# A change to a kernel

A Trainium2 kernel in Tile for eight cores. Each change is traced through the code before it is run; then its result is given, and at the end why.

## The inputs

From the reference program:

~~~python
D_MODEL = 1024
BATCH = 1
SEQ = 256
DEPTH = 1
HEAD_DIM = 64
N_Q_HEADS = D_MODEL // HEAD_DIM
N_KV_HEADS = N_Q_HEADS // 4
Q_PER_KV = N_Q_HEADS // N_KV_HEADS
ATTN_WIDTH = N_Q_HEADS * HEAD_DIM
KV_WIDTH = N_KV_HEADS * HEAD_DIM
WINDOW = 128
ATTN_BLOCK = 128
ROPE_THETA = 10000.0
CONV_WIDTH = D_MODEL
CONV_KERNEL = 3
N_BRANCH = 2
IN_WIDTH = ATTN_WIDTH + 2 * KV_WIDTH + 3 * CONV_WIDTH + N_BRANCH * D_MODEL
N_EXPERTS = 32
TOP_K = 4
D_FF = D_MODEL
SWIGLU_LIMIT = 7.0
SWIGLU_ALPHA = 1.702
MOE_BLOCK = 128
RMS_EPS = 1e-5
kernel_name = "hybrid_swa_shortconv_moe_block"
_drawn_inputs = setup_float32
def setup_float32(seed: int = 0) -> dict:
    key = jax.random.key(0)
    ks = jax.random.split(key, 20)
    f32 = jnp.float32
    nrm = lambda k, shape, s: jax.random.normal(k, shape, f32) * s
    L = DEPTH
    return {
        "x": nrm(ks[0], (BATCH, SEQ, D_MODEL), 1.0),
        "g_mix": 1.0 + nrm(ks[1], (L, D_MODEL), 0.02),
        "w_in": nrm(ks[2], (L, D_MODEL, IN_WIDTH), D_MODEL ** -0.5),
        "b_in": nrm(ks[3], (L, IN_WIDTH), 0.02),
        "sinks": nrm(ks[4], (L, N_Q_HEADS), 0.5),
        "w_conv": nrm(ks[5], (L, CONV_KERNEL, CONV_WIDTH), CONV_KERNEL ** -0.5),
        "w_attn_o": nrm(ks[6], (L, ATTN_WIDTH, D_MODEL), ATTN_WIDTH ** -0.5),
        "w_conv_o": nrm(ks[7], (L, CONV_WIDTH, D_MODEL), CONV_WIDTH ** -0.5),
        "w_out": nrm(ks[8], (L, D_MODEL, D_MODEL), D_MODEL ** -0.5),
        "g_ffn": 1.0 + nrm(ks[9], (L, D_MODEL), 0.02),
        "w_router": nrm(ks[10], (L, D_MODEL, N_EXPERTS), D_MODEL ** -0.5),
        "b_router": nrm(ks[11], (L, N_EXPERTS), 0.01),
        "w_gate": nrm(ks[12], (L, N_EXPERTS, D_MODEL, D_FF), D_MODEL ** -0.5),
        "b_gate": nrm(ks[13], (L, N_EXPERTS, D_FF), 0.02),
        "w_up": nrm(ks[14], (L, N_EXPERTS, D_MODEL, D_FF), D_MODEL ** -0.5),
        "b_up": nrm(ks[15], (L, N_EXPERTS, D_FF), 0.02),
        "w_down": nrm(ks[16], (L, N_EXPERTS, D_FF, D_MODEL), D_FF ** -0.5),
        "b_down": nrm(ks[17], (L, N_EXPERTS, D_MODEL), 0.02),
        "g_final": 1.0 + nrm(ks[18], (D_MODEL,), 0.02),
    }
def setup_float32(seed=0):
    import zlib
    import numpy as np
    out = dict(_drawn_inputs(seed))
    spreads = {}
    factors = {'sinks': 4.911, 'b_gate': 6.776, 'b_up': 8.0, 'b_down': 6.53, 'g_final': 2.902}
    for name, (base, spread) in spreads.items():
        noise = np.random.default_rng([zlib.crc32(name.encode()), seed]).standard_normal(out[name].shape)
        drawn = base * np.exp(spread * noise) if base else spread * noise
        out[name] = __import__('jax').numpy.asarray(drawn.astype(out[name].dtype))
    for name, factor in factors.items():
        out[name] = (out[name] * factor).astype(out[name].dtype)
    return out
def setup_inputs():
    return {k: jnp.asarray(v).astype(jnp.bfloat16) for k, v in setup_float32(0).items()}
~~~

## The kernel

This version passes the check below. Parts that the changes do not touch are left out, as marked.

~~~python
import math
import ml_dtypes
import numpy as np
from concourse import bass, mybir
from concourse.replica_groups import get_hbm_peer
ALL = ("core_a", "core_b", "hbm")
GROUPS = [list(range(8))]
BF = mybir.dt.bfloat16
F32 = mybir.dt.float32
OP = mybir.AluOpType
ACT = mybir.ActivationFunctionType
AX = mybir.AxisListType
CAP = 64
MORE = 256 - CAP
NWARM = 18
NCH = 4
CW = 1024 // NCH
def input_shard_spec():
    return {
        "sinks": (None, ALL),
        "w_conv": (None, None, ALL),
        "w_attn_o": (None, None, ALL),
        "w_conv_o": (None, None, ALL),
        "w_out": (None, None, ALL),
        "w_router": (None, ALL, None),
        "w_gate": (None, ALL, None, None),
        "b_gate": (None, ALL, None),
        "w_up": (None, ALL, None, None),
        "b_up": (None, ALL, None),
        "w_down": (None, ALL, None, None),
        "b_down": (None, ALL, None),
    }
def rope_tables():
    inv = 10000.0 ** (-np.arange(32, dtype=np.float32) / 32)
    ang = np.arange(256, dtype=np.float32)[None, :] * inv[:, None].astype(np.float32)
    return np.concatenate([np.cos(ang), np.sin(ang)], axis=1).astype(ml_dtypes.bfloat16)
def kernel(tc, ins, outs):
    nc = tc.nc
    sync = mybir.DependencyInfo(mybir.DependencyClass.Sync, mybir.DependencyReason.DATA)
    pid_s = nc.sync.partition_id()
    pid_v = nc.vector.partition_id()
    kvh = pid_s // 2
    with (
        tc.sbuf_pool(name="wts", bufs=1) as wp,
        tc.sbuf_pool(name="cst", bufs=1) as cp,
# ... lines 46 to 48 left out
    ):
        n_ps = [0]
        def psum(shape, dt=F32):
            n_ps[0] += 1
            return pp.tile(shape, dt, name=f"ps{n_ps[0]}", tag="ps")
        x = ap.tile([128, 2, 1024], BF, name="x", tag="x4")
        nc.sync.dma_start(out=x[:, 0, :], in_=ins["x"][0, 0:128, :])
        nc.scalar.dma_start(out=x[:, 1, :], in_=ins["x"][0, 128:256, :])
        gT = cp.tile([128, 8], BF, name="gT")
        nc.scalar.dma_start(out=gT[:], in_=ins["g_mix"][0].rearrange("(p o) -> p o", p=128))
        w_in = ins["w_in"][0].rearrange("(p o) f -> p o f", o=8)
        b_in = ins["b_in"]
        def slot(name, shape, dt, tag):
            return wp.tile(shape, dt, name=name, tag=tag)
        mrk = cp.tile([1, 2], F32, name="mrk")
        half_s = (pid_s % 2) * 4
        pair_s = pid_s // 2
        def wseg(off, dst, n=256):
            nc.sync.dma_start(out=dst, in_=w_in[:, bass.ds(half_s, 4), bass.ds(off, n)])
            return dst
        s0 = slot("wqcc", [128, 2, 4, 256], BF, "w_gate30")
        s1 = slot("wcxcb", [128, 2, 4, 256], BF, "w_gate31")
        s2 = slot("wgagc", [128, 2, 4, 256], BF, "w_gate32")
        s3 = slot("wkv", [128, 4, 192], BF, "w_gate33")
        wq = wseg(pair_s * 256, s0[:, 0])
        wk0 = wseg(pair_s * 64 + 1024, s3[:, :, 64:128], 64)
        wv = wseg(pair_s * 64 + 1280, s3[:, :, 128:192], 64)
        tab32 = cp.tile([32, 512], BF, name="tab32")
        nc.scalar.dma_start(out=tab32[:], in_=nc.inline_tensor(rope_tables(), name="rope")[:, :])
        wcc = wseg(pair_s * 256 + 2560, s0[:, 1])
        wcx = wseg(pair_s * 256 + 3584, s1[:, 0])
        wcb = wseg(pair_s * 256 + 1536, s1[:, 1])
        wga = wseg(pair_s * 256 + 4608, s2[:, 0])
        wgc = wseg(pair_s * 256 + 5632, s2[:, 1])
        snk = cp.tile([1, 2], BF, name="snk")
        nc.sync.dma_start(out=snk[:], in_=ins["sinks"][0].unsqueeze(0))
        wc3 = cp.tile([3, 128], BF, name="wc3")
        nc.sync.dma_start(out=wc3[:], in_=ins["w_conv"][0])
        s4 = slot("waoco", [128, 2, 8, 128], BF, "w_up30")
        wao, wco = s4[:, 0], s4[:, 1]
        nc.sync.dma_start(out=wco, in_=ins["w_conv_o"][0].rearrange("(p o) f -> p o f", p=128))
        nc.sync.dma_start(out=wao, in_=ins["w_attn_o"][0].rearrange("(p o) f -> p o f", p=128))
        wou = wp.tile([128, 8, 128], BF, name="wou")
        nc.sync.dma_start(out=wou[:], in_=ins["w_out"][0].rearrange("(p o) f -> p o f", p=128))
        one = cp.tile([128, 128], F32, name="one")
        nc.vector.memset(one[:], 1.0)
        mhalf = cp.tile([128, 2], F32, name="mhalf")
        nc.vector.memset(mhalf[:], -0.5)
        onesb = cp.tile([128, 256], BF, name="onesb")
        nc.vector.memset(onesb[:], 1.0)
        zero = cp.tile([128, 128], F32, name="zero")
        nc.vector.memset(zero[:], 0.0)
        warm = cp.tile([128, 512], BF, name="warm")
        nc.vector.memset(warm[:], 0.0)
        atl = cp.tile([128, 2], F32, name="atl")
        nc.scalar.activation(atl[:], mhalf[:], ACT.Exp)
        ident = cp.tile([128, 128], BF, name="ident")
        nc.gpsimd.affine_select(ident[:], one[:], pattern=[[-1, 128]], compare_op=OP.is_equal, fill=0.0, base=0, channel_multiplier=1)
        mask = cp.tile([128, 2, 128], BF, name="mask")
        nc.gpsimd.affine_select(mask[:, 0, :], zero[:], pattern=[[1, 128]], compare_op=OP.is_ge, fill=-1e9, base=-1, channel_multiplier=-1)
        nc.gpsimd.affine_select(mask[:, 1, :], zero[:], pattern=[[-1, 128]], compare_op=OP.is_ge, fill=-1e9, base=0, channel_multiplier=1)
        ltri = cp.tile([128, 128], BF, name="ltri")
        nc.gpsimd.affine_select(ltri[:], one[:], pattern=[[1, 128]], compare_op=OP.is_ge, fill=0.0, base=-1, channel_multiplier=-1)
        iot = cp.tile([128, CAP], F32, name="iot")
        nc.gpsimd.iota(iot[:], pattern=[[1, CAP]], base=0, channel_multiplier=0, allow_small_or_imprecise_dtypes=True)
        i32c = cp.tile([128, 32], F32, name="i32c")
        last_iota = nc.gpsimd.iota(i32c[:], pattern=[[1, 32]], base=0, channel_multiplier=0, allow_small_or_imprecise_dtypes=True)
        for st in ("e1", "e2", "c", "o"):
            tc.hold_ready_signals(GROUPS, last_iota.ins, stream=st)
        def keep_warm(n, after=()):
            pw_ = psum([128, 512])
            for _ in range(n):
                w_ = nc.tensor.matmul(pw_[:], warm[:, 0:128], warm[:], start=True, stop=True)
                for i in after:
                    tc.add_manual_dep(w_.ins, i.ins.name, sync, reason="keep warm")
        keep_warm(NWARM)
        sel4 = cp.tile([32, 4, 32], BF, name="sel4")
        nc.vector.tensor_copy(sel4[:], ident[0:32, 0:32].unsqueeze(1).to_broadcast([32, 4, 32]))
        pst0 = psum([128, 512])
        nc.tensor.matmul(pst0[:], sel4[:].rearrange("p a b -> p (a b)"), tab32[:], start=True, stop=True)
        tab = cp.tile([128, 512], BF, name="tab")
        nc.scalar.activation(tab[:], pst0[:], ACT.Copy)
        cos, sin = tab[:, 0:256], tab[:, 256:512]
        ss1 = ap.tile([128, 2], F32, name="ss1")
        junk = slot("junk", [128, 1024], BF, "w_gate22")
        junkv = slot("junkv", [128, 1024], BF, "w_gate23")
        nc.scalar.activation(junk[:], x[:, 0, :], ACT.Square, accum_out=ss1[:, 0:1])
        nc.vector.scalar_tensor_tensor(junkv[:], x[:, 1, :], 1.0, x[:, 1, :], OP.mult, OP.mult, accum_out=ss1[:, 1:2])
        ms1 = ap.tile([128, 2], F32, name="ms1")
        rs1 = ap.tile([128, 2], F32, name="rs1")
        half_v = (pid_v % 2) * 4
        gTf = cp.tile([128, 4], F32, name="gTf")
        nc.vector.tensor_copy(gTf[:], gT[:, bass.ds(half_v, 4)])
        hn = slot("hn", [128, 2, 4, 128], BF, "w_gate20")
        hT = slot("hT", [128, 4, 256], BF, "w_up31")
        nc.vector.tensor_scalar(ms1[:], ss1[:], 1.0 / 1024.0, 1e-5, OP.mult, OP.add)
        pw1 = nc.gpsimd.tensor_tensor(rs1[:], ms1[:], mhalf[:], OP.pow)
        pid_g = nc.gpsimd.partition_id()
        kva = pid_g // 2
        brow = cp.tile([7, 128], BF, name="brow")
        bv = cp.tile([1, 64], BF, name="bv")
        with tc.issue_after(pw1.ins):
            nc.gpsimd.dma_start(out=brow[0:1, :], in_=b_in[:, bass.ds(pid_g * 128, 128)])
            nc.gpsimd.dma_start(out=brow[1:2, 0:64], in_=b_in[:, bass.ds(kva * 64 + 1024, 64)])
            nc.gpsimd.dma_start(out=brow[1:2, 64:128], in_=b_in[:, bass.ds(kva * 64 + 1024, 64)])
            nc.gpsimd.dma_start(
                out=brow[2:7, :],
                in_=b_in[:, 1536:].rearrange("a (s f) -> (a s) f", f=1024)[:, bass.ds(pid_g * 128, 128)],
            )
            nc.gpsimd.dma_start(out=bv[:], in_=b_in[:, bass.ds(kva * 64 + 1280, 64)])
        for t in range(2):
            nc.vector.tensor_scalar(
                hn[:, t].rearrange("k o p -> k p o"),
                x[:, t, :].rearrange("k (p o) -> k p o", o=8)[:, :, bass.ds(half_v, 4)],
                rs1[:, t : t + 1],
                None,
                OP.mult,
            )
            ps = psum([128, 4, 128], BF)
            for o in range(4):
                nc.tensor.transpose(ps[:, o, :], hn[:, t, o, :], ident[:])
            tt = slice(t * 128, (t + 1) * 128)
            if t == 0:
                nc.vector.tensor_tensor(hT[:, :, tt], ps[:], gTf[:].unsqueeze(2).to_broadcast([128, 4, 128]), OP.mult)
            else:
                for o in range(4):
                    nc.scalar.activation(hT[:, o, tt], ps[:, o, :], ACT.Copy, scale=gTf[:, o : o + 1])
        stream = []
        small = []
        nosync = mybir.DependencyInfo(mybir.DependencyClass.NoSync, mybir.DependencyReason.DATA)
        def bulk(t, src, after=(), split_last=False):
            n = src.shape[1] // 2
            parts = [slice(0, n), slice(n, 2 * n)]
            if split_last:
                cuts = [0, 2, 4, 5, 6, 8]
                parts = [slice(a, b) for a, b in zip(cuts, cuts[1:])]
            for part in parts:
                d = nc.sync.dma_start(out=t[:, part], in_=src[:, part])
                if part.start % n:
                    continue
                for w in after:
                    tc.add_manual_dep(d.ins, w.ins.name, nosync, reason="slot order")
                if len(stream) >= 4:
                    tc.add_manual_dep(d.ins, stream[-4].ins.name, sync, reason="pace")
                stream.append(d)
                if len(stream) % 2 and len(stream) > 4 and small:
                    dst, src2 = small.pop(0)
                    nc.sync.dma_start(out=dst, in_=src2)
        wg, wu, wd = {}, {}, {}
        def load_gate_up(e, nm, dst, after=()):
            src = ins[nm][0, e].rearrange("(p o) f -> p o f", p=128)
            for h in range(4):
                t = slot(f"{nm}{e}{h}", [128, 2, 1024], BF, f"{nm}{e}{h}")
                bulk(t, src[:, 2 * h : 2 * h + 2, :], after)
                dst[e, h] = t
        def load_down(c):
            for e in range(4):
                t = slot(f"w_down{e}{c}", [128, 8, CW], BF, f"{('w_gate', 'w_up')[c % 2]}{c // 2}{e}")
                src = ins["w_down"][0, e].rearrange("(f p) d -> p f d", p=128)[:, :, c * CW : (c + 1) * CW]
                bulk(t, src, split_last=(c == NCH - 1 and e == 3))
                wd[e, c] = t
        gfw = cp.tile([1, 1024], BF, name="gfw")
        gfo = cp.tile([1, 128], BF, name="gfo")
        wr = cp.tile([128, 32], BF, name="wr")
        brt = cp.tile([16, 32], BF, name="brt")
        bgr = cp.tile([32, 2, 128], BF, name="bgr")
        bdn = cp.tile([4, 1024], BF, name="bdn")
        gfr = cp.tile([1, 1024], BF, name="gfr")
        small += [
            (gfw[:], ins["g_ffn"][:]),
            (gfo[:], ins["g_ffn"][:, bass.ds(pid_s * 128, 128)]),
            (wr[:], ins["w_router"][0]),
            (brt[:], ins["b_router"][0].partition_broadcast(16)),
            (bgr[:, 0, :], ins["b_gate"][0].rearrange("e (f m) -> (e f) m", m=128)),
            (bgr[:, 1, :], ins["b_up"][0].rearrange("e (f m) -> (e f) m", m=128)),
            (bdn[:], ins["b_down"][0]),
            (gfr[:], ins["g_final"][:].unsqueeze(0)),
        ]
        for e in range(2):
            load_gate_up(e, "w_gate", wg)
            load_gate_up(e, "w_up", wu)
        def exchange(name, every, mine, **pat):
            with tc.collective(replica_groups=GROUPS, shared_outs=[every], sems=1, stream=name) as cc:
                (recv,) = cc.sems
                inc = cc.remote_dma_broadcast_einops(every, mine, remote_sem=recv, **pat)
                cc.wait_inc(recv, inc, acquire=[every])
        pid_t = nc.tensor.partition_id()
        own_t = (pid_t % 2) * 128
        peer_t = 128 - own_t
        nc.vector.tensor_copy(s3[:, :, 0:64], wk0)
        selkk = cp.tile([64, 128], BF, name="selkk")
        for j in range(2):
            nc.vector.tensor_copy(selkk[:, 64 * j : 64 * j + 64], ident[0:64, 0:64])
        snd = slot("snd", [128, 7, 256], BF, "w_up33")
        rcv = slot("rcv", [128, 7, 256], BF, "w_up32")
        n_ev = [0]
        def peer_part(k, w, dyn=True):
            ps = psum([128, 256])
            for o in range(4):
                nc.tensor.matmul(ps[:], w[:, o, bass.ds(peer_t, 128)] if dyn else w[:, o, :], hT[:, o, :], start=(o == 0), stop=(o == 3))
            n_ev[0] += 1
            if n_ev[0] % 2:
                nc.scalar.activation(snd[:, k, :], ps[:], ACT.Copy)
            else:
                nc.vector.tensor_copy(snd[:, k, :], ps[:])
        def send(name, ks):
            sl = slice(ks[0], ks[-1] + 1)
            with tc.collective(replica_groups=GROUPS, shared_outs=[rcv[:, sl]], sems=1, stream=name) as cc:
                for arm in tc.SwitchCoreId([mybir.EngineType.Pool], n=128):
                    p = get_hbm_peer(arm.pa)
                    cc.remote_dma(
                        rcv[:, sl], snd[:, sl], remote_sem=cc.sems[0], pid=p.peer_pid, routing_id=p.peer_routing_id, dma_engine_mask=p.peer_dma_mask
                    )
                cc.wait_inc(cc.sems[0], bin(p.peer_dma_mask).count("1"), acquire=[rcv[:, sl]])
        peer_part(0, wq)
        peer_part(1, s3[:, :, 64:192], dyn=False)
        send("e1", [0, 1])
        for k, w in ((2, wcc), (3, wcx), (4, wcb), (5, wga), (6, wgc)):
            peer_part(k, w)
        send("e2", [2, 3, 4, 5, 6])
        mark = nc.gpsimd.memset(mrk[:], 0.0)
        tc.keep_in_program_order(mark)
        for st in ("mg", "lg", "x2", "pk", "rn"):
            tc.hold_ready_signals(GROUPS, mark.ins, stream=st)
        psb0 = psum([128, 8], BF)
        nc.tensor.transpose(psb0[:, 0:7], brow[:], ident[0:7, 0:7])
        bc = cp.tile([128, 7], F32, name="bc")
        nc.vector.tensor_copy(bc[:], psb0[:, 0:7])
        bch = cp.tile([128, 2], F32, name="bch")
        nc.vector.tensor_scalar(bch[:], bc[:, 5:7], 0.5, None, OP.mult)
        def proj(w, k):
            ps = psum([128, 256])
            for o in range(4):
                nc.tensor.matmul(ps[:], w[:, o, bass.ds(own_t, 128)], hT[:, o, :], start=(o == 0), stop=False)
            nc.tensor.matmul(ps[:], ident[:], rcv[:, k, :], start=False, stop=True)
            return ps
        def proj_k():
            ps = psum([128, 256])
            for o in range(4):
                nc.tensor.matmul(ps[:], s3[:, o, 0:128], hT[:, o, :], start=(o == 0), stop=False)
            nc.tensor.matmul(ps[:], selkk[:], rcv[0:64, 1, :], start=False, stop=True)
            return ps
        rot = cp.tile([128, 2, 2, 32], BF, name="rot")
        idv = ident[:].rearrange("p (h j d) -> p h j d", h=2, j=2)
        nc.vector.tensor_scalar(rot[:, :, 0, :], idv[:, :, 1, :], -1.0, None, OP.mult)
        nc.vector.tensor_copy(rot[:, :, 1, :], idv[:, :, 0, :])
        rot = rot[:].rearrange("p h j d -> p (h j d)")
        qk = []
        qkp = slot("qkp", [128, 4, 256], BF, "w_gate21")
        rpp = slot("rpp", [128, 4, 256], F32, "w_gate22")
        for j in range(2):
            ps = proj_k() if j else proj(wq, 0)
            raw, r = qkp[:, 2 * j], qkp[:, 2 * j + 1]
            a, b = rpp[:, 2 * j], rpp[:, 2 * j + 1]
            nc.scalar.activation(raw, ps[:], ACT.Identity, bias=bc[:, j : j + 1])
            pr = psum([128, 256])
            nc.tensor.matmul(pr[:], rot, raw, start=True, stop=True)
            nc.vector.scalar_tensor_tensor(a, ps[:], bc[:, j : j + 1], cos, OP.add, OP.mult)
            nc.vector.tensor_tensor(b, pr[:], sin, OP.mult)
# ... lines 308 to 310 left out
        v = ap.tile([128, 2, 64], BF, name="v")
        psv = psum([128, 2, 64])
        for t in range(2):
            tt = slice(t * 128, (t + 1) * 128)
            for o in range(4):
                nc.tensor.matmul(psv[:, t, :], hT[:, o, tt], s3[:, o, 128:192], start=(o == 0), stop=False)
            nc.tensor.matmul(psv[:, t, :], rcv[64:128, 1, tt], ident[64:128, 64:128], start=False, stop=False)
            nc.tensor.matmul(psv[:, t, :], onesb[0:1, 0:128], bv[:], start=False, stop=True)
        nc.scalar.activation(v[:], psv[:], ACT.Copy)
        pw = psum([128, 4], BF)
        nc.tensor.transpose(pw[:, 0:3], wc3[:], ident[0:3, 0:3])
        wcv = cp.tile([128, 3], F32, name="wcv")
        nc.vector.tensor_copy(wcv[:], pw[:, 0:3])
        sk = cp.tile([128, 2], F32, name="sk")
        psk = psum([128, 2])
        nc.tensor.matmul(psk[:], onesb[0:1, 0:128], snk[:], start=True, stop=True)
        nc.vector.tensor_copy(sk[:], psk[:])
        cvp = slot("cvp", [128, 4, 256], F32, "w_up21")
        cc_sb = cvp[:, 0]
        psc = proj(wcc, 2)
        nc.scalar.activation(cc_sb, psc[:], ACT.Identity, bias=bc[:, 3:4])
        sc = []
        mx = ap.tile([128, 2, 2], F32, name="mx")
        for h in range(2):
            s = psum([128, 3, 128])
            pb = slice(64 * h, 64 * h + 64)
            nc.tensor.matmul(s[:, 0, :], ident[:], mask[:, 1, :], start=True, stop=False)
            nc.tensor.matmul(s[:, 0, :], qT[pb, 0:128], kT[pb, 0:128], start=False, stop=True)
            nc.tensor.matmul(s[:, 1:3, :], ident[:], mask[:], start=True, stop=False)
            nc.tensor.matmul(s[:, 1:3, :], qT[pb, 128:256], kT[pb, :], start=False, stop=True)
            nc.vector.tensor_reduce(mx[:, h, 0:1], s[:, 0, :], axis=AX.X, op=OP.max)
            nc.vector.tensor_reduce(mx[:, h, 1:2], s[:, 1:3, :], axis=AX.XY, op=OP.max)
            sc.append(s)
        m = ap.tile([128, 2, 2], F32, name="m")
        skb = sk[:].unsqueeze(2).to_broadcast([128, 2, 2])
        nc.vector.scalar_tensor_tensor(m[:], mx[:], 0.125, skb, OP.mult, OP.max)
        nm_ = ap.tile([128, 2, 2], F32, name="nm")
        nc.vector.tensor_scalar(nm_[:], m[:], -1.0, None, OP.mult)
        esd = ap.tile([128, 2, 2], F32, name="esd")
        nc.vector.tensor_tensor(esd[:], skb, m[:], OP.subtract)
        den = ap.tile([128, 2, 2], F32, name="den")
        pr_ = slot("probs", [128, 2, 3, 128], BF, "w_gate23")
# ... lines 353 to 355 left out
        es = ap.tile([128, 2, 2], F32, name="es")
        nc.scalar.activation(es[:], esd[:], ACT.Exp)
        dn2 = ap.tile([128, 2, 2], F32, name="dn2")
        nc.vector.tensor_tensor(dn2[:], den[:], es[:], OP.add)
        rd = ap.tile([128, 2, 2], F32, name="rd")
# ... lines 361 to 372 left out
        oc = ap.tile([128, 2, 256], BF, name="oc")
        oc_w = [nc.vector.scalar_tensor_tensor(oc[:, 1, :], psb[:], bc[:, 2:3], y3, OP.add, OP.mult)]
        co_all = ap.tile([128, 2, 8, 256], BF, name="co_all", tag="big8")
# ... lines 376 to 379 left out
        for h in range(2):
# ... lines 381 to 383 left out
            for j in range(3):
                nc.tensor.transpose(pt[:, j, :], pr_[:, h, j, :], ident[:])
            if h == 0:
                nc.vector.tensor_copy(pT[:, h], pt[:])
            else:
                nc.scalar.activation(pT[:, h], pt[:], ACT.Copy)
            ob = slice(64 * h, 64 * h + 64)
            nc.tensor.matmul(po[ob, 0:128], v[:, 0, :], pT[:, h, 0, :], start=True, stop=True)
            nc.tensor.matmul(po[ob, 128:256], v[:, 0, :], pT[:, h, 1, :], start=True, stop=False)
            nc.tensor.matmul(po[ob, 128:256], v[:, 1, :], pT[:, h, 2, :], start=False, stop=True)
        oc_w.append(nc.scalar.activation(oc[:, 0, :], po[:], ACT.Copy))
        exchange("o", o_all, oc[:, 0, :], repeat="R (a o) t -> S (R a) o t", sizes={"o": 8})
        tg = []
        for k, w in ((0, wga), (1, wgc)):
            ps = proj(w, 5 + k)
            t = ap.tile([128, 256], F32, name=f"tg{k}")
            oc_w.append(nc.scalar.activation(t[:], ps[:], ACT.Tanh, scale=0.5, bias=bch[:, k : k + 1]))
            tg.append(t)
        atl3 = cp.tile([128, 1], F32, name="atl3")
        nc.scalar.activation(atl3[:], tg[1][:, 0:1], ACT.Copy)
        nc.scalar.activation(atl3[:], one[:, 0:1], ACT.Sqrt)
        load_gate_up(2, "w_gate", wg, oc_w)
        load_gate_up(2, "w_up", wu)
        load_gate_up(3, "w_gate", wg)
        sel16f = cp.tile([128, 16], F32, name="sel16f")
        nc.vector.tensor_reduce(sel16f[:], ident[:].rearrange("k (r a) -> k a r", a=16), axis=AX.X, op=OP.add)
        sel32 = cp.tile([128, 32], BF, name="sel32")
        nc.vector.memset(sel32[:], 0.0)
        nc.vector.tensor_copy(sel32[:, 0:16], sel16f[:])
        selx = cp.tile([128, 16], BF, name="selx")
        nc.vector.tensor_copy(selx[:], ident[:, bass.ds(pid_v * 16, 16)])
        iown = cp.tile([128, 4], F32, name="iown")
        nc.vector.tensor_copy(iown[:], i32c[:, bass.ds(pid_v * 4, 4)])
        xs = ap.tile([128, 2, 128], BF, name="xs")
        nc.vector.tensor_copy(xs[:], x[:, :, bass.ds(pid_v * 128, 128)])
        psx0 = psum([128, 2, 128], BF)
        for t in range(2):
            nc.tensor.transpose(psx0[:, t, :], xs[:, t, :], ident[:])
        xsT = ap.tile([128, 256], BF, name="xsT")
        nc.vector.tensor_copy(xsT[:], psx0[:].rearrange("p t k -> p (t k)"))
        gfTf = cp.tile([128, 8], F32, name="gfTf")
        psgf = psum([128, 9])
        for o in range(8):
            nc.tensor.matmul(psgf[:, o : o + 1], gfw[0:1, o::8], onesb[0:1, 0:1], start=True, stop=True)
        nc.tensor.matmul(psgf[:, 8:9], gfo[:], onesb[0:1, 0:1], start=True, stop=True)
        nc.vector.tensor_copy(gfTf[:], psgf[:, 0:8])
        gfof = cp.tile([128, 1], F32, name="gfof")
        nc.vector.tensor_copy(gfof[:], psgf[:, 8:9])
        wrg = cp.tile([128, 32], F32, name="wrg")
        nc.vector.tensor_scalar(wrg[:], wr[:], gfof[:, 0:1], None, OP.mult)
        gfin = cp.tile([128, 1024], BF, name="gfin")
        for k in range(2):
            psg0 = psum([128, 512])
            nc.tensor.matmul(psg0[:], onesb[0:1, 0:128], gfr[:, k * 512 : (k + 1) * 512], start=True, stop=True)
            nc.vector.tensor_copy(gfin[:, k * 512 : (k + 1) * 512], psg0[:])
        psbg = psum([128, 2, 32], BF)
        for k in range(2):
            nc.tensor.transpose(psbg[:, k, :], bgr[:, k, :], ident[0:32, 0:32])
        bgu = cp.tile([128, 2, 32], F32, name="bgu")
        nc.vector.tensor_copy(bgu, psbg[:])
        mm = []
        for k, w, src in ((1, wco, c_all), (0, wao, o_all)):
# ... lines 446 to 448 left out
            ma = ap.tile([128, 256], F32, name=f"ma{k}")
            nc.vector.scalar_tensor_tensor(ma[:], tg[k][:], 1.0, ps[:], OP.add, OP.mult)
            mm.append(ma)
        mg = ap.tile([128, 256], BF, name="mg")
        nc.vector.tensor_tensor(mg[:], mm[0][:], mm[1][:], OP.add)
        mg_all = ap.tile([128, 8, 256], BF, name="mg_all", tag="big4")
        exchange("mg", mg_all[:], mg[:], repeat="R (a o) t -> S (R a) o t", sizes={"o": 8})
        psd = psum([128, 256])
        for r in range(8):
            nc.tensor.matmul(psd[:], wou[:, r, :], mg_all[:, r, :], start=(r == 0), stop=(r == 7))
        x2T = ap.tile([128, 256], F32, name="x2T")
        nc.vector.scalar_tensor_tensor(x2T[:], psd[:], 0.5, xsT[:], OP.mult, OP.add)
        sq = ap.tile([128, 256], F32, name="sq")
        nc.scalar.activation(sq[:], x2T[:], ACT.Square)
        psl = psum([128, 2, 33])
        for t in range(2):
            ts = slice(t * 128, (t + 1) * 128)
            nc.tensor.matmul(psl[:, t, 0:32], x2T[:, ts], wrg[:], start=True, stop=True)
            nc.tensor.matmul(psl[:, t, 32:33], sq[:, ts], one[:, 0:1], start=True, stop=True)
        lgp = ap.tile([128, 2, 33], F32, name="lgp")
        nc.vector.tensor_copy(lgp[:], psl[:])
        lgg = ap.tile([128, 2, 33], F32, name="lgg")
        exchange("lg", lgg[:], lgp[:], rearrange="R (S a) t f -> S (R a) t f")
        x2b = ap.tile([128, 256], BF, name="x2b")
        nc.vector.tensor_copy(x2b[:], x2T[:])
        ps2 = psum([128, 2, 128], BF)
        for t in range(2):
            nc.tensor.transpose(ps2[:, t, :], x2b[:, t * 128 : (t + 1) * 128], ident[:])
        x2n = ap.tile([128, 2, 128], BF, name="x2n")
        nc.scalar.activation(x2n[:], ps2[:], ACT.Copy)
        x2a = ap.tile([128, 2, 1024], BF, name="x2a")
        exchange("x2", x2a[:].rearrange("p t (r f) -> p t r f", r=8), x2n[:], repeat="R p t f -> S p t R f")
        lgr = psum([16, 2, 33])
        nc.tensor.matmul(lgr[:], sel16f[:], lgg[:], start=True, stop=True)
        ms2 = ap.tile([16, 2], F32, name="ms2")
        raw_i = nc.vector.tensor_scalar(ms2[:], lgr[:, :, 32], 1.0 / 1024.0, 1e-5, OP.mult, OP.add)
        keep_warm(8, after=[raw_i])
        pk = ap.tile([16, 2, 9], F32, name="pk")
        sd2 = ap.tile([16, 2], F32, name="sd2")
# ... lines 488 to 490 left out
        lg = ap.tile([16, 2, 32], F32, name="lg")
        mx8 = ap.tile([16, 2, 8], F32, name="mx8")
        ix8 = ap.tile([16, 2, 8], mybir.dt.uint32, name="ix8")
# ... lines 494 to 499 left out
        pka = ap.tile([128, 2, 9], F32, name="pka")
        exchange("pk", pka[:], pk[:], repeat="R a t f -> S (R a) t f")
        ix8f = pka[:, :, 4:8]
        hit = ap.tile([128, 2, 4, 4], F32, name="hit")
        nc.vector.tensor_tensor(
            hit[:], iown[:].unsqueeze(1).unsqueeze(3).to_broadcast([128, 2, 4, 4]), ix8f.unsqueeze(2).to_broadcast([128, 2, 4, 4]), OP.is_equal
        )
        selo = ap.tile([128, 2, 4], F32, name="selo")
        nc.vector.tensor_reduce(selo[:], hit[:], axis=AX.X, op=OP.add)
        selb = ap.tile([128, 2, 4], BF, name="selb")
        nc.vector.tensor_copy(selb[:], selo[:])
        psn = psum([1, 4])
        for t in range(2):
            nc.tensor.matmul(psn[:], onesb[:, 0:1], selb[:, t, :], start=(t == 0), stop=(t == 1))
        nmax = ap.tile([1, 1], F32, name="nmax")
        nc.vector.tensor_reduce(nmax[:], psn[:], axis=AX.X, op=OP.max)
        nint = ap.tile([1, 1], mybir.dt.int32, name="nint")
        nc.vector.tensor_copy(nint[:], nmax[:])
        count = nc.values_load(nint[0:1, 0:1], min_val=0, max_val=256)
        ed = ap.tile([128, 2, 4], F32, name="ed")
        raw_i = nc.vector.tensor_tensor(ed[:], pka[:, :, 0:4], pka[:, :, 0:1].to_broadcast([128, 2, 4]), OP.subtract)
        ew = ap.tile([128, 2, 4], F32, name="ew")
# ... lines 522 to 527 left out
        off = ap.tile([128, 2, 4], F32, name="off")
        nc.vector.tensor_scalar(off[:], selo[:], -1024.0, 1024.0, OP.mult, OP.add)
        pos = ap.tile([128, 2, 4], F32, name="pos")
        nc.vector.tensor_tensor(pos[:], pps[:], off[:], OP.add)
        oh = ap.tile([128, 2, 4, CAP], BF, name="oh")
        pg = ap.tile([128, 2, 4, CAP], BF, name="pg")
# ... lines 534 to 538 left out
        hg = ap.tile([128, 8, 4 * CAP], BF, name="hg", tag="big4")
# ... lines 540 to 551 left out
        sw = ap.tile([128, 2], F32, name="sw")
        nc.vector.tensor_reduce(sw[:], ew[:], axis=AX.X, op=OP.add)
        rsw = ap.tile([128, 2], F32, name="rsw")
        nc.vector.reciprocal(rsw[:], sw[:])
        tw = ap.tile([128, 2, 4], F32, name="tw")
        nc.vector.tensor_tensor(tw[:], ew[:], rsw[:].unsqueeze(2).to_broadcast([128, 2, 4]), OP.mult)
        hw = ap.tile([128, 2, 4, 4], F32, name="hw")
        nc.vector.tensor_tensor(hw[:], hit[:], tw[:].unsqueeze(2).to_broadcast([128, 2, 4, 4]), OP.mult)
        ownw = ap.tile([128, 2, 4], F32, name="ownw")
        nc.vector.tensor_reduce(ownw[:], hw[:], axis=AX.X, op=OP.add)
        ownb = ap.tile([128, 2, 4], BF, name="ownb")
        nc.vector.tensor_copy(ownb[:], ownw[:])
        ownh = ap.tile([128, 2, 4], F32, name="ownh")
        nc.vector.tensor_scalar(ownh[:], ownw[:], 0.5, None, OP.mult)
        pwt = ap.tile([128, 2, 4, CAP], BF, name="pwt")
        for t in range(2):
            nc.vector.tensor_tensor(pwt[:, t], oh[:, t], ownh[:, t, :].unsqueeze(2).to_broadcast([128, 4, CAP]), OP.mult)
        pc = ap.tile([128, 2, 256], BF, name="pc")
# ... lines 570 to 577 left out
        wT = ap.tile([4, 256], BF, name="wT")
        nc.scalar.activation(wT[:], psw[:].rearrange("p t k -> p (t k)"), ACT.Copy)
        load_gate_up(3, "w_up", wu, py_w)
        yx = ap.tile([128, 2, 1024], BF, name="yx")
        nc.gpsimd.memset(yx[:], 0.0)
        wdx = ap.tile([128, 8, CW], BF, name="wdx", tag="x4")
        fbt = ap.tile([128, 4096], BF, name="fbt", tag="big8")
# ... lines 585 to 587 left out
        hgx = ap.tile([128, 8, MORE], BF, name="hgx")
        tmx = ap.tile([128, 4, MORE], F32, name="tmx")
        pcx = ap.tile([128, 2, 256], BF, name="pcx")
        ybx = ap.tile([128, 2, CW], BF, name="ybx")
        posx = ap.tile([128, 2], F32, name="posx")
# ... lines 593 to 652 left out
        ewp = ap.tile([128, 4, 8, CAP], F32, name="ewp", tag="big8")
        for e in range(4):
# ... lines 655 to 678 left out
            a = ap.tile([128, 8, CAP], BF, name=f"aT{e}")
# ... lines 680 to 684 left out
        atl2 = cp.tile([128, 1], F32, name="atl2")
        nc.scalar.activation(atl2[:], aT[3][:, 0, 0:1], ACT.Copy)
        nc.scalar.activation(atl2[:], one[:, 0:1], ACT.Sqrt)
        ssf = ap.tile([64, 3], F32, name="ssf")
        ss3 = ap.tile([64, 1], F32, name="ss3")
        msl = ap.tile([64, 1], F32, name="msl")
        rsl = ap.tile([64, 1], F32, name="rsl")
        rs3 = ap.tile([128, 2], F32, name="rs3")
        HEAD = (NCH - 1) * CW
# ... lines 694 to 698 left out
        atr = ap.tile([128, 3, 128], BF, name="atr")
        adT = ap.tile([128, 3, 256], BF, name="adT")
        dsel = cp.tile([128, 128], BF, name="dsel")
# ... lines 702 to 704 left out
        def open_acc(c):
            cs = slice(c * CW, (c + 1) * CW)
            acc[c] = [psum([128, CW]) for _ in range(2)]
            for t in range(2):
                nc.tensor.matmul(acc[c][t][:], wT[:, t * 128 : (t + 1) * 128], bdn[:, cs], start=True, stop=False)
                nc.tensor.matmul(acc[c][t][:], ident[:], yx[:, t, cs], start=False, stop=False)
                nc.tensor.matmul(acc[c][t][:], dsel[:], x2a[:, t, cs], start=False, stop=False)
        def down(ps, c, g, fk, end=7):
            for f, k in fk:
                nc.tensor.matmul(ps[64 * k : 64 * k + 64, :], aT[2 * g + k][:, f, :], wd[2 * g + k, c][:, f, :], start=(f == 0), stop=(f == (end if k else 7)))
        def evac(ps):
            yb = tp.tile([128, CW], BF, name="yb", bufs=3)
            nc.scalar.activation(yb[:], ps[:], ACT.Copy)
            return yb
        def combine(c, g, yb):
            for t in range(2):
                nc.tensor.matmul(acc[c][t][:], pc[:, g, t * 128 : (t + 1) * 128], yb[:], start=False, stop=(g == 1))
        def close_acc(c, dst):
            nc.vector.tensor_copy(dst[:, 0, :], acc[c][0][:])
            nc.scalar.activation(dst[:, 1, :], acc[c][1][:], ACT.Copy)
        both = [(f, k) for f in range(8) for k in range(2)]
        with tc.manual_schedule(engines={mybir.EngineType.PE}):
# ... lines 727 to 751 left out
            tc.add_manual_dep(late.ins, stream[-3].ins.name, sync, reason="behind the weights")
# ... lines 753 to 766 left out
            def own(src):
                ps = psum([64, src.shape[-1]])
                for t in range(2):
                    nc.tensor.matmul(ps[32 * t : 32 * t + 32, :], sel32[:], src[:, t, :], start=True, stop=True)
                return ps
# ... lines 772 to 777 left out
        def spread(name, dst, src):
            with tc.collective(replica_groups=GROUPS, shared_outs=[dst], sems=1, stream=name) as cc:
                (recv,) = cc.sems
                inc = 0
                for t in range(2):
                    inc += cc.remote_dma_broadcast_einops(dst[:, t, :], src[32 * t : 32 * t + 16, :], remote_sem=recv, repeat="R a f -> S (R a) f")
                cc.wait_inc(recv, inc, acquire=[dst])
        junk2 = tp.tile([64, 512], BF, name="junk2", bufs=1)
        with tc.manual_schedule(engines={mybir.EngineType.DVE}):
# ... lines 787 to 798 left out
            def scale(eng, t, cs):
                xo = xg[:, t, cs]
                if eng is nc.scalar:
                    nc.scalar.activation(xo, xo, ACT.Copy, scale=rs3[:, t : t + 1])
                else:
                    nc.vector.tensor_scalar(xo, xo, rs3[:, t : t + 1], None, OP.mult)
            A, B = slice(0, 640), slice(640, 1024)
# ... lines 806 to 813 left out
~~~

## The check

Each version is built for the chip and then run in the instruction-level simulator with its race detector on. The run must end, and the outputs must be finite and agree with the reference within bounds. A version can fail by a data race, a semaphore race, a deadlock, NaN or inf, wrong values, a read of memory that it has not written, or a refusal by the build. The simulator fills memory that was never written with NaN and refuses most reads of bytes that still belong to an earlier tile. Tile gives a tile its slot at its first write; tiles of one tag take their slots in the order in which the code first writes them, while other ready work may be reordered; a deadlock over slots is found when the kernel is built.

## Change 1, to the kernel above

~~~diff
--- before.py
+++ after.py
@@ -4,6 +4,7 @@
 from concourse import bass, mybir
 from concourse.replica_groups import get_hbm_peer
 ALL = ("core_a", "core_b", "hbm")
+SWAP = ("hbm", "core_a", "core_b")
 GROUPS = [list(range(8))]
 BF = mybir.dt.bfloat16
 F32 = mybir.dt.float32
@@ -21,8 +22,8 @@
         "w_conv": (None, None, ALL),
         "w_attn_o": (None, None, ALL),
         "w_conv_o": (None, None, ALL),
-        "w_out": (None, None, ALL),
-        "w_router": (None, ALL, None),
+        "w_out": (None, None, SWAP),
+        "w_router": (None, SWAP, None),
         "w_gate": (None, ALL, None, None),
         "b_gate": (None, ALL, None),
         "w_up": (None, ALL, None, None),
@@ -51,18 +52,22 @@
         def psum(shape, dt=F32):
             n_ps[0] += 1
             return pp.tile(shape, dt, name=f"ps{n_ps[0]}", tag="ps")
-        x = ap.tile([128, 2, 1024], BF, name="x", tag="x4")
-        nc.sync.dma_start(out=x[:, 0, :], in_=ins["x"][0, 0:128, :])
-        nc.scalar.dma_start(out=x[:, 1, :], in_=ins["x"][0, 128:256, :])
-        gT = cp.tile([128, 8], BF, name="gT")
-        nc.scalar.dma_start(out=gT[:], in_=ins["g_mix"][0].rearrange("(p o) -> p o", p=128))
-        w_in = ins["w_in"][0].rearrange("(p o) f -> p o f", o=8)
-        b_in = ins["b_in"]
+        half_s = (pid_s % 2) * 4
+        pair_s = pid_s // 2
         def slot(name, shape, dt, tag):
             return wp.tile(shape, dt, name=name, tag=tag)
+        s4 = slot("waoco", [128, 2, 8, 128], BF, "w_up30")
+        wao, wco = s4[:, 0], s4[:, 1]
+        nc.sync.dma_start(out=wco, in_=ins["w_conv_o"][0].rearrange("(p o) f -> p o f", p=128))
+        nc.sync.dma_start(out=wao, in_=ins["w_attn_o"][0].rearrange("(p o) f -> p o f", p=128))
+        gr = cp.tile([1, 1024], BF, name="gr")
+        nc.scalar.dma_start(out=gr[:], in_=ins["g_mix"][:])
+        x = ap.tile([128, 2, 512], BF, name="x", tag="x4")
+        for t in range(2):
+            nc.sync.dma_start(out=x[:, t, :], in_=ins["x"][0, t * 128 : (t + 1) * 128, bass.ds((pid_s % 2) * 512, 512)])
+        w_in = ins["w_in"][0].rearrange("(o p) f -> p o f", p=128)
+        b_in = ins["b_in"]
         mrk = cp.tile([1, 2], F32, name="mrk")
-        half_s = (pid_s % 2) * 4
-        pair_s = pid_s // 2
         def wseg(off, dst, n=256):
             nc.sync.dma_start(out=dst, in_=w_in[:, bass.ds(half_s, 4), bass.ds(off, n)])
             return dst
@@ -84,10 +89,6 @@
         nc.sync.dma_start(out=snk[:], in_=ins["sinks"][0].unsqueeze(0))
         wc3 = cp.tile([3, 128], BF, name="wc3")
         nc.sync.dma_start(out=wc3[:], in_=ins["w_conv"][0])
-        s4 = slot("waoco", [128, 2, 8, 128], BF, "w_up30")
-        wao, wco = s4[:, 0], s4[:, 1]
-        nc.sync.dma_start(out=wco, in_=ins["w_conv_o"][0].rearrange("(p o) f -> p o f", p=128))
-        nc.sync.dma_start(out=wao, in_=ins["w_attn_o"][0].rearrange("(p o) f -> p o f", p=128))
         wou = wp.tile([128, 8, 128], BF, name="wou")
         nc.sync.dma_start(out=wou[:], in_=ins["w_out"][0].rearrange("(p o) f -> p o f", p=128))
         one = cp.tile([128, 128], F32, name="one")
@@ -129,25 +130,28 @@
         tab = cp.tile([128, 512], BF, name="tab")
         nc.scalar.activation(tab[:], pst0[:], ACT.Copy)
         cos, sin = tab[:, 0:256], tab[:, 256:512]
+        snd = slot("snd", [128, 4 + 7 * 256], BF, "w_up33")
+        rcv = slot("rcv", [128, 4 + 7 * 256], BF, "w_up32")
+        snd7, rcv7 = (b[:, 4:].rearrange("p (k t) -> p k t", k=7) for b in (snd, rcv))
         ss1 = ap.tile([128, 2], F32, name="ss1")
-        junk = slot("junk", [128, 1024], BF, "w_gate22")
-        junkv = slot("junkv", [128, 1024], BF, "w_gate23")
+        junk = slot("junk", [128, 512], BF, "w_gate22")
+        junkv = slot("junkv", [128, 512], BF, "w_gate23")
         nc.scalar.activation(junk[:], x[:, 0, :], ACT.Square, accum_out=ss1[:, 0:1])
         nc.vector.scalar_tensor_tensor(junkv[:], x[:, 1, :], 1.0, x[:, 1, :], OP.mult, OP.mult, accum_out=ss1[:, 1:2])
-        ms1 = ap.tile([128, 2], F32, name="ms1")
-        rs1 = ap.tile([128, 2], F32, name="rs1")
+        nc.vector.tensor_copy(snd[:, 0:2], ss1[:])
+        nc.vector.tensor_tensor(snd[:, 2:4], ss1[:], snd[:, 0:2], OP.subtract)
         half_v = (pid_v % 2) * 4
+        psgt = psum([128, 8])
+        for o in range(8):
+            nc.tensor.matmul(psgt[:, o : o + 1], gr[0:1, o * 128 : (o + 1) * 128], onesb[0:1, 0:1], start=True, stop=True)
         gTf = cp.tile([128, 4], F32, name="gTf")
-        nc.vector.tensor_copy(gTf[:], gT[:, bass.ds(half_v, 4)])
-        hn = slot("hn", [128, 2, 4, 128], BF, "w_gate20")
+        nc.vector.tensor_copy(gTf[:], psgt[:, bass.ds(half_v, 4)])
         hT = slot("hT", [128, 4, 256], BF, "w_up31")
-        nc.vector.tensor_scalar(ms1[:], ss1[:], 1.0 / 1024.0, 1e-5, OP.mult, OP.add)
-        pw1 = nc.gpsimd.tensor_tensor(rs1[:], ms1[:], mhalf[:], OP.pow)
         pid_g = nc.gpsimd.partition_id()
         kva = pid_g // 2
         brow = cp.tile([7, 128], BF, name="brow")
         bv = cp.tile([1, 64], BF, name="bv")
-        with tc.issue_after(pw1.ins):
+        with tc.issue_after(last_iota.ins):
             nc.gpsimd.dma_start(out=brow[0:1, :], in_=b_in[:, bass.ds(pid_g * 128, 128)])
             nc.gpsimd.dma_start(out=brow[1:2, 0:64], in_=b_in[:, bass.ds(kva * 64 + 1024, 64)])
             nc.gpsimd.dma_start(out=brow[1:2, 64:128], in_=b_in[:, bass.ds(kva * 64 + 1024, 64)])
@@ -157,16 +161,9 @@
             )
             nc.gpsimd.dma_start(out=bv[:], in_=b_in[:, bass.ds(kva * 64 + 1280, 64)])
         for t in range(2):
-            nc.vector.tensor_scalar(
-                hn[:, t].rearrange("k o p -> k p o"),
-                x[:, t, :].rearrange("k (p o) -> k p o", o=8)[:, :, bass.ds(half_v, 4)],
-                rs1[:, t : t + 1],
-                None,
-                OP.mult,
-            )
             ps = psum([128, 4, 128], BF)
             for o in range(4):
-                nc.tensor.transpose(ps[:, o, :], hn[:, t, o, :], ident[:])
+                nc.tensor.transpose(ps[:, o, :], x[:, t, o * 128 : (o + 1) * 128], ident[:])
             tt = slice(t * 128, (t + 1) * 128)
             if t == 0:
                 nc.vector.tensor_tensor(hT[:, :, tt], ps[:], gTf[:].unsqueeze(2).to_broadcast([128, 4, 128]), OP.mult)
@@ -216,7 +213,7 @@
         gfr = cp.tile([1, 1024], BF, name="gfr")
         small += [
             (gfw[:], ins["g_ffn"][:]),
-            (gfo[:], ins["g_ffn"][:, bass.ds(pid_s * 128, 128)]),
+            (gfo[:], ins["g_ffn"][:, bass.ds((pid_s % 2) * 512 + pair_s * 128, 128)]),
             (wr[:], ins["w_router"][0]),
             (brt[:], ins["b_router"][0].partition_broadcast(16)),
             (bgr[:, 0, :], ins["b_gate"][0].rearrange("e (f m) -> (e f) m", m=128)),
@@ -239,8 +236,6 @@
         selkk = cp.tile([64, 128], BF, name="selkk")
         for j in range(2):
             nc.vector.tensor_copy(selkk[:, 64 * j : 64 * j + 64], ident[0:64, 0:64])
-        snd = slot("snd", [128, 7, 256], BF, "w_up33")
-        rcv = slot("rcv", [128, 7, 256], BF, "w_up32")
         n_ev = [0]
         def peer_part(k, w, dyn=True):
             ps = psum([128, 256])
@@ -248,11 +243,11 @@
                 nc.tensor.matmul(ps[:], w[:, o, bass.ds(peer_t, 128)] if dyn else w[:, o, :], hT[:, o, :], start=(o == 0), stop=(o == 3))
             n_ev[0] += 1
             if n_ev[0] % 2:
-                nc.scalar.activation(snd[:, k, :], ps[:], ACT.Copy)
+                nc.scalar.activation(snd7[:, k, :], ps[:], ACT.Copy)
             else:
-                nc.vector.tensor_copy(snd[:, k, :], ps[:])
+                nc.vector.tensor_copy(snd7[:, k, :], ps[:])
         def send(name, ks):
-            sl = slice(ks[0], ks[-1] + 1)
+            sl = slice(4 + 256 * ks[0] if ks[0] else 0, 4 + 256 * (ks[-1] + 1))
             with tc.collective(replica_groups=GROUPS, shared_outs=[rcv[:, sl]], sems=1, stream=name) as cc:
                 for arm in tc.SwitchCoreId([mybir.EngineType.Pool], n=128):
                     p = get_hbm_peer(arm.pa)
@@ -266,6 +261,22 @@
         for k, w in ((2, wcc), (3, wcx), (4, wcb), (5, wga), (6, wgc)):
             peer_part(k, w)
         send("e2", [2, 3, 4, 5, 6])
+        ms1 = ap.tile([128, 2], F32, name="ms1")
+        rs1 = ap.tile([128, 2], F32, name="rs1")
+        nc.vector.tensor_tensor(ms1[:], rcv[:, 0:2], rcv[:, 2:4], OP.add)
+        nc.vector.tensor_tensor(ms1[:], ms1[:], ss1[:], OP.add)
+        nc.vector.tensor_scalar(ms1[:], ms1[:], 1.0 / 1024.0, 1e-5, OP.mult, OP.add)
+        nc.gpsimd.tensor_tensor(rs1[:], ms1[:], mhalf[:], OP.pow)
+        dg = slot("dg", [128, 2, 128], F32, "w_gate22")
+        psr = psum([128, 2, 128])
+        for t in range(2):
+            nc.vector.tensor_scalar(dg[:, t, :], ident[:], rs1[:, t : t + 1], None, OP.mult)
+            nc.tensor.matmul(psr[:, t, :], one[:], dg[:, t, :], start=True, stop=True)
+        rsb = psr[:].rearrange("p t k -> p (t k)")
+        hS = slot("hS", [128, 4, 256], BF, "w_gate20")
+        nc.vector.tensor_tensor(hS[:], hT[:], rsb.unsqueeze(1).to_broadcast([128, 4, 256]), OP.mult)
+        for sl in (slice(0, 2), slice(2, 7)):
+            nc.vector.tensor_tensor(rcv7[:, sl], rcv7[:, sl], rsb.unsqueeze(1).to_broadcast([128, sl.stop - sl.start, 256]), OP.mult)
         mark = nc.gpsimd.memset(mrk[:], 0.0)
         tc.keep_in_program_order(mark)
         for st in ("mg", "lg", "x2", "pk", "rn"):
@@ -279,14 +290,14 @@
         def proj(w, k):
             ps = psum([128, 256])
             for o in range(4):
-                nc.tensor.matmul(ps[:], w[:, o, bass.ds(own_t, 128)], hT[:, o, :], start=(o == 0), stop=False)
-            nc.tensor.matmul(ps[:], ident[:], rcv[:, k, :], start=False, stop=True)
+                nc.tensor.matmul(ps[:], w[:, o, bass.ds(own_t, 128)], hS[:, o, :], start=(o == 0), stop=False)
+            nc.tensor.matmul(ps[:], ident[:], rcv7[:, k, :], start=False, stop=True)
             return ps
         def proj_k():
             ps = psum([128, 256])
             for o in range(4):
-                nc.tensor.matmul(ps[:], s3[:, o, 0:128], hT[:, o, :], start=(o == 0), stop=False)
-            nc.tensor.matmul(ps[:], selkk[:], rcv[0:64, 1, :], start=False, stop=True)
+                nc.tensor.matmul(ps[:], s3[:, o, 0:128], hS[:, o, :], start=(o == 0), stop=False)
+            nc.tensor.matmul(ps[:], selkk[:], rcv7[0:64, 1, :], start=False, stop=True)
             return ps
         rot = cp.tile([128, 2, 2, 32], BF, name="rot")
         idv = ident[:].rearrange("p (h j d) -> p h j d", h=2, j=2)
@@ -313,8 +324,8 @@
         for t in range(2):
             tt = slice(t * 128, (t + 1) * 128)
             for o in range(4):
-                nc.tensor.matmul(psv[:, t, :], hT[:, o, tt], s3[:, o, 128:192], start=(o == 0), stop=False)
-            nc.tensor.matmul(psv[:, t, :], rcv[64:128, 1, tt], ident[64:128, 64:128], start=False, stop=False)
+                nc.tensor.matmul(psv[:, t, :], hS[:, o, tt], s3[:, o, 128:192], start=(o == 0), stop=False)
+            nc.tensor.matmul(psv[:, t, :], rcv7[64:128, 1, tt], ident[64:128, 64:128], start=False, stop=False)
             nc.tensor.matmul(psv[:, t, :], onesb[0:1, 0:128], bv[:], start=False, stop=True)
         nc.scalar.activation(v[:], psv[:], ACT.Copy)
         pw = psum([128, 4], BF)
@@ -415,7 +426,7 @@
         iown = cp.tile([128, 4], F32, name="iown")
         nc.vector.tensor_copy(iown[:], i32c[:, bass.ds(pid_v * 4, 4)])
         xs = ap.tile([128, 2, 128], BF, name="xs")
-        nc.vector.tensor_copy(xs[:], x[:, :, bass.ds(pid_v * 128, 128)])
+        nc.vector.tensor_copy(xs[:], x[:, :, bass.ds((pid_v // 2) * 128, 128)])
         psx0 = psum([128, 2, 128], BF)
         for t in range(2):
             nc.tensor.transpose(psx0[:, t, :], xs[:, t, :], ident[:])
@@ -476,8 +487,12 @@
             nc.tensor.transpose(ps2[:, t, :], x2b[:, t * 128 : (t + 1) * 128], ident[:])
         x2n = ap.tile([128, 2, 128], BF, name="x2n")
         nc.scalar.activation(x2n[:], ps2[:], ACT.Copy)
+        x2r = slot("x2r", [128, 2, 8, 128], BF, "w_up31")
+        exchange("x2", x2r[:], x2n[:], repeat="R p t f -> S p t R f")
         x2a = ap.tile([128, 2, 1024], BF, name="x2a")
-        exchange("x2", x2a[:].rearrange("p t (r f) -> p t r f", r=8), x2n[:], repeat="R p t f -> S p t R f")
+        for h in range(2):
+            cp_ = nc.scalar.copy if h else nc.gpsimd.tensor_copy
+            cp_(x2a[:].rearrange("p t (h b f) -> p t h b f", h=2, b=4)[:, :, h], x2r[:].rearrange("p t (b h) f -> p t h b f", h=2)[:, :, h])
         lgr = psum([16, 2, 33])
         nc.tensor.matmul(lgr[:], sel16f[:], lgg[:], start=True, stop=True)
         ms2 = ap.tile([16, 2], F32, name="ms2")
~~~

### Trace

1. Hunks in order.
   - `SWAP`: `w_out` columns and `w_router` rows are sharded with `hbm` as the major axis.
   - Head: `s4` moves first. `gr` [1,1024] replaces `gT`. `x` becomes [128,2,512], holding half of the features. `w_in` becomes `(o p)`.
   - `snd`/`rcv` are [128,1796] with 4 statistic columns, in tags `w_up33`/`w_up32`.
   - `junk`/`junkv` are halved. `psgt` is a PSUM tile. `hn` is gone. The Pool DMAs go behind `last_iota`.
   - Transposes read raw `x`, and the `gfo` offset changes.
   - `peer_part`/`send` use the new offsets.
   - A new block follows `e2`: `ms1`, `rs1`, `dg` (`w_gate22`), `psr`, `hS` (`w_gate20`) and in-place scaling of `rcv7`.
   - `proj`, `proj_k` and `psv` use `hS`/`rcv7`. The `xs` offset changes.
   - `x2r` (`w_up31`) receives `x2` and is copied into `x2a`.

2. Sharding. With `ALL`, the printed code pairs core pid with `pid*128` (`brow`, the old `xs`), so `hbm` is the minor axis, pid%2. Under `SWAP` the block number is (pid%2)*4 + pid//2.
   - Core 0 holds columns 0..127, core 1 holds 512..639, core 5 holds 512+256=768..895, and core 7 holds 896..1023.
   - `gfo` reads (pid%2)*512 + pair*128, which is 768 for core 5.
   - `xs` reads columns (pid//2)*128 of the local half: core 5 has columns 512..1023 and takes 256..383 of them, hence 768.
   - `w_router` rows are the same block. The three agree, and the largest slice ends at 3*128+128=512, in bounds.

3. Do features align between `w_in` and `hT`? `w_in[p, o]` is row o*128+p, and `bass.ds(half_s, 4)` takes o from 0 or 4. `x[:, t, o*128:(o+1)*128]` transposed gives local feature o*128+p at partition p, globally (half*4+o)*128+p. `psgt[p, o]` is `gr[o*128+p]`, and `gTf` takes `bass.ds(half_v, 4)`. All three name one feature. Each `psgt` column is a lone start/stop matmul, so one clearing another's bits loses no sum.

4. Norm statistics. `ss1` now sums 512 features. `snd[:, 0:2]` holds it rounded to bf16, and `snd[:, 2:4]` holds the remainder. For `e1`, `ks[0]` is 0, so `sl` is 0:516. For `e2` it is 516:1796. Columns 0..3 are written by the two vector lines, 4..515 by `peer_part(0)` and `peer_part(1)`, and the rest by parts 2..6. No unwritten byte is sent. The peer's pair plus the fp32 `ss1` gives the full sum, then /1024 + 1e-5, then pow -0.5.

5. Does each path get the scale exactly once? `hT` is unscaled, and the products sent are unscaled. The receiver multiplies `rcv7[:, 0:2]` and `rcv7[:, 2:7]` by `rsb`, and its own half uses `hS = hT*rsb`. Summing `one[k, m]*dg[k, t, j]` over k leaves `rs1[j, t]`, token t*128+j on every partition; `hT`'s free axis is that token order. `bv` and `bc` enter unscaled, as they should. `psv` uses `hS` and `rcv7[64:128, 1, tt]`. No printed projection of this core's own half still reads `hT`. The added bf16 rounding of received partials is of order 2^-9.

6. Operands. `dg` and `one` are both fp32, like `x2T` with `wrg`. `hS` and the `rcv7` scaling have one SBUF and one PSUM tensor, so the Trainium skill's limit of one PSUM tensor input for a VectorE instruction holds. Pool's `pow` and `tensor_copy` have only SBUF operands. `psr` is 1024 B, inside a bank. The in-place `rcv7` output coincides exactly with its input.

7. Race on `rcv`? Remote writes land in [0,516) and [516,1796), and each collective has `acquire=[rcv[:, sl]]`. The local reads and rewrites come after both in code and touch those ranges, so they are ordered behind the acquire. No later remote write targets `rcv`.

8. Could Pool block? `pow` waits for `ms1`, which waits for the peer's `e1`. The peer's `e1` needs its parts and this core's ready signal, held only behind `last_iota`. It does not need this core's `pow`. `mark` follows `pow` in program order. No cycle appears.

9. Slots.
   - `w_gate22`: `junk`, `dg`, `rpp`, weights. `w_gate20`: `hS`, weights, whose DMA comes after the last `proj`.
   - `w_up31`: `hT`, `x2r`, then `w_up` of expert 3.
   - The release of `hT` waits for the peer matmuls and for the `hS` multiply. The x2 ready signal, behind `mark`, may therefore wait for `hS`. That needs `pow`, before `mark`, plus PE and DVE work independent of later Pool work, so it resolves.
   - `x2r` is 2*8*128*2=4096 B, exactly the weight slot. The weight DMA that follows waits for the two copies, which need only `x2`.

10. `x2r` order. Rank r = 2b+h holds feature h*512+b*128+f. `(b h)` on the source and `(h b f)` on the destination put it there; rank 5 (b=2, h=1) lands at 768. h=0 and h=1 write disjoint halves of `x2a`, so all 1024 columns are filled. `acquire=[every]` covers `x2r`, and the copies read it afterwards. Pool's copy waits on `x2` alone, and its order against `pk` is the same on every core.

11. Moved reads. `half_s` and `slot` are defined before use. `brow` loses the order after the old `pow` but needs only `b_in`. `x` in tag `x4` is read last by `xs`; `wdx` is written later.

12. SBUF space. `gr` adds 2048 B, `gT` gives back a small tile, and `x4` stays at 4096 because of `wdx`. Printed tiles in bytes: `wp` 32*4096+2048=133120, `cp` about 19808, `ap` about 56224, `tp` 2560, together 211712. The Trainium skill gives about 208 KiB usable. Margin is about 1,100 B before tiles in omitted lines (such as `pT` and `xg`), whose sizes and tags are not visible. The pool lines are also omitted, so the true total cannot be formed. This stays a real but unproven risk of refusal.

13. Weighing. Values, slots, orders and bounds all close. The riskiest new access is the remote write of `x2r` into `hT`'s bytes; the release of `hT` after `nc.vector.tensor_tensor(hS[:], hT[:], ...)` ahead of the x2 ready signal closes it. The only open point is the 2 KiB of SBUF growth. The forecast is a pass, with a build refusal for space as the main alternative.

Verdict before the run: it passes the check (chance of passing: 74 in 100).

### Result

The version passed the check.

## Why change 1 passed

A near version produced NaN or inf:

~~~text
concourse.bass_interp.WorkerFailure: Worker process crashed during simulation: 2 (exit code 1), 4 (exit code 1)
Worker 2 raised bass_rust.NonfiniteError: snd_202 has 2 nan elements, 0.0030281007751937986%
(The other workers' errors are in this exception's `raised`, and on stderr.)
~~~

From that version to this one:

~~~diff
--- before.py
+++ after.py
@@ -139,5 +139,6 @@
         nc.scalar.activation(junk[:], x[:, 0, :], ACT.Square, accum_out=ss1[:, 0:1])
         nc.vector.scalar_tensor_tensor(junkv[:], x[:, 1, :], 1.0, x[:, 1, :], OP.mult, OP.mult, accum_out=ss1[:, 1:2])
-        nc.vector.tensor_copy(snd[:, 0:4].bitcast(F32), ss1[:])
+        nc.vector.tensor_copy(snd[:, 0:2], ss1[:])
+        nc.vector.tensor_tensor(snd[:, 2:4], ss1[:], snd[:, 0:2], OP.subtract)
         half_v = (pid_v % 2) * 4
         psgt = psum([128, 8])
@@ -263,5 +264,6 @@
         ms1 = ap.tile([128, 2], F32, name="ms1")
         rs1 = ap.tile([128, 2], F32, name="rs1")
-        nc.vector.tensor_tensor(ms1[:], ss1[:], rcv[:, 0:4].bitcast(F32), OP.add)
+        nc.vector.tensor_tensor(ms1[:], rcv[:, 0:2], rcv[:, 2:4], OP.add)
+        nc.vector.tensor_tensor(ms1[:], ms1[:], ss1[:], OP.add)
         nc.vector.tensor_scalar(ms1[:], ms1[:], 1.0 / 1024.0, 1e-5, OP.mult, OP.add)
         nc.gpsimd.tensor_tensor(rs1[:], ms1[:], mhalf[:], OP.pow)
~~~

The riskiest spot is the statistics carried in `snd`, a bf16 tile of which slices are sent to the peer by `cc.remote_dma`. An fp32 sum has to cross in bf16 columns. The lines that keep this right are `nc.vector.tensor_copy(snd[:, 0:2], ss1[:])` and `nc.vector.tensor_tensor(snd[:, 2:4], ss1[:], snd[:, 0:2], OP.subtract)`: each of the four columns is a genuine bf16 number, a rounded sum and its remainder, and the receiver adds both to its own `ss1`.

The near version wrote `snd[:, 0:4].bitcast(F32)`. The low half of an fp32 word is arbitrary bits; read as bf16, an all-ones exponent field with a nonzero mantissa is a NaN. The message reports 2 NaN elements in `snd_202` at 0.00303 %, about 66,000 elements, which fits `e1`'s 128 × 516 = 66,048. So the rule comes from the message: for this slice `snd[:, sl]`, sent without a bitcast, the elements are checked as finite in the tile's own dtype. That the two lie in the low halves is likely; the message does not name columns.

The remaining risks close as well: `SWAP`, `gfo` and `xs` name one feature block, `rsb` is applied once per path, and `acquire=[rcv[:, sl]]` orders the rewrites of `rcv7`.

On a chip. No chip run of this version is shown, and a pass in the simulator leaves that open.

The trace in hindsight. The forecast was right. Step 4 decided it on values: columns 0..3 and all later ones are written before they are sent, and the sum is rebuilt from rounded part plus remainder. It did not ask why the split was needed. Step 12's sums hold for the printed tiles, with each tile rounded up to 32 B; it says itself that the true total cannot be formed, and the build settles the space doubt. Steps 8 and 9 rested partly on how held ready signals behave; the passing run settles that for the checker. Step 9's "whose DMA comes after the last `proj`" is true of the code order, and the slot release makes that DMA wait for the reads of `hS`.

To carry over. When fp32 values travel inside a bf16 buffer that is itself sent as bf16, check whether the sent elements are finite in the buffer's own dtype; a rounded part plus a remainder keeps them so, a bitcast need not.
